# A change to a kernel

A Trainium2 kernel in raw Bass. Each change is traced through the code before it is run; then its result is given, and at the end why.

## The inputs

From the reference program:

~~~python
D_MODEL = 1024
BATCH = 1
SEQ = 512
DEPTH = 1
CTX_LEN = 256
GRID_W = 64
N_SUBLAYERS = 3
D_FF = 2816
FFN_HALF = 0.5
GLA_HEADS = 4
GLA_DK = 64
GLA_DV = 128
GLA_GATE_RANK = 16
GLA_GATE_NORMALIZER = 16.0
HGRN_HEADS = 4
HGRN_DK = 128
HGRN_DV = 128
GLA_QK = GLA_HEADS * GLA_DK
GLA_V = GLA_HEADS * GLA_DV
HGRN_K = HGRN_HEADS * HGRN_DK
HGRN_V = HGRN_HEADS * HGRN_DV
MIX_WIDTH = GLA_V + HGRN_V
IN_SPLITS = (GLA_QK, GLA_QK, GLA_V, GLA_V, GLA_GATE_RANK, GLA_GATE_RANK, HGRN_K, HGRN_K, HGRN_K, HGRN_V, HGRN_V)
IN_WIDTH = sum(IN_SPLITS)
CHUNK = 32
LN_EPS = 1e-5
NORM_EPS = 1e-6
POS_THETA = 10000.0
DN_ALPHA = (2.0 * DEPTH) ** 0.25
DN_BETA = (8.0 * DEPTH) ** -0.25
kernel_name = "hybrid_gla_hgrn2_dit_layer"
_drawn_inputs = setup_inputs
def setup_inputs(seed: int = 0) -> dict:
    key = jax.random.key(seed)
    ks = jax.random.split(key, 24)
    f32 = jnp.float32
    def w(k, shape, fan_in, scale=1.0):
        return jax.random.normal(k, shape, f32) * (scale * fan_in ** -0.5)
    def noise(k, shape, scale):
        return jax.random.normal(k, shape, f32) * scale
    n_mod = 3 * N_SUBLAYERS
    return {
        "x": jax.random.normal(ks[0], (BATCH, SEQ, D_MODEL), f32),
        "c": jax.random.normal(ks[1], (BATCH, D_MODEL), f32),
        "ctx": jax.random.normal(ks[2], (BATCH, CTX_LEN, D_MODEL), f32),
        "c_ctx": jax.random.normal(ks[3], (D_MODEL,), f32),
        "w_ada": w(ks[4], (DEPTH, D_MODEL, n_mod * D_MODEL), D_MODEL, 0.5),
        "b_ada": noise(ks[5], (DEPTH, n_mod * D_MODEL), 0.02),
        "ln_gain": 1.0 + noise(ks[6], (DEPTH, N_SUBLAYERS, D_MODEL), 0.05),
        "ln_bias": noise(ks[7], (DEPTH, N_SUBLAYERS, D_MODEL), 0.02),
        "ffn1_w_in": w(ks[8], (DEPTH, D_MODEL, 2 * D_FF), D_MODEL),
        "ffn1_w_out": w(ks[9], (DEPTH, D_FF, D_MODEL), D_FF, DN_BETA),
        "w_mix_in": w(ks[10], (DEPTH, D_MODEL, IN_WIDTH), D_MODEL),
        "gla_a2_fwd": w(ks[11], (DEPTH, GLA_GATE_RANK, GLA_QK), GLA_GATE_RANK),
        "gla_a2_bwd": w(ks[12], (DEPTH, GLA_GATE_RANK, GLA_QK), GLA_GATE_RANK),
        "gla_a_bias_fwd": noise(ks[13], (DEPTH, GLA_QK), 0.1),
        "gla_a_bias_bwd": noise(ks[14], (DEPTH, GLA_QK), 0.1),
        "hgrn_lb_logits": noise(ks[15], (2, DEPTH + 1, HGRN_K), 0.1),
        "gla_norm_gain": 1.0 + noise(ks[16], (DEPTH, GLA_DV), 0.05),
        "hgrn_norm_gain": 1.0 + noise(ks[17], (DEPTH, HGRN_DV), 0.05),
        "w_mix_out": w(ks[18], (DEPTH, MIX_WIDTH, D_MODEL), MIX_WIDTH, DN_BETA),
        "ffn2_w_in": w(ks[19], (DEPTH, D_MODEL, 2 * D_FF), D_MODEL),
        "ffn2_w_out": w(ks[20], (DEPTH, D_FF, D_MODEL), D_FF, DN_BETA),
    }
def setup_inputs(seed=0):
    import zlib
    import numpy as np
    out = dict(_drawn_inputs(seed))
    spreads = {}
    factors = {'ctx': 7.275,
     'c_ctx': 8.0,
     'b_ada': 5.222,
     'gla_a2_fwd': 3.587,
     'gla_a_bias_fwd': 8.0,
     'gla_a_bias_bwd': 8.0,
     'hgrn_lb_logits': 8.0,
     'gla_norm_gain': 8.0,
     'hgrn_norm_gain': 8.0}
    for name, (base, spread) in spreads.items():
        noise = np.random.default_rng([zlib.crc32(name.encode()), seed]).standard_normal(out[name].shape)
        drawn = base * np.exp(spread * noise) if base else spread * noise
        out[name] = jnp.asarray(drawn.astype(out[name].dtype))
    for name, factor in factors.items():
        out[name] = (out[name] * factor).astype(out[name].dtype)
    return out
~~~

## The kernel

This version passes the check below. Parts that the changes do not touch are left out, as marked.

~~~python
from contextlib import ExitStack
import concourse.bass as bass
from concourse import mybir
F32 = mybir.dt.float32
F32R = mybir.dt.float32r
I32 = mybir.dt.int32
ALU = mybir.AluOpType
ACT = mybir.ActivationFunctionType
P = 128
D = 1024
KT = D // P
FF = 2816
CTX, SEQ = 256, 512
TOK = CTX + SEQ
TT = TOK // 128
TC, TL = CTX // P, SEQ // P
# ... lines 17 to 20 left out
W = 512
# ... lines 22 to 26 left out
SLOT = 8 * 256
ADA_FIRST, ADA_BLOCKS, ADA_SLOTS = 8, 36, 6
ADA_SEQ = [0, 4, 1, 5, 2, 6, 3, 7] + list(range(8, ADA_BLOCKS))
GROUPS = [("G", 0), ("G", 1), ("H", 0), ("H", 1), ("H", 2), ("H", 3)]
# ... lines 31 to 39 left out
def weight_jobs():
    jobs = []
    def ffn(tag):
        for part, tiles in enumerate(FFN_PARTS[tag]):
# ... lines 44 to 48 left out
    jobs.append(("LR",))
    for g, (kind, _) in enumerate(GROUPS):
        jobs.extend(("mix", g, name) for name in (("q", "gate0", "k", "gate1") if kind == "G" else
                                                  ("q", "f0", "gate0", "f1")))
    jobs.extend(("early", ks) for ks in range(2))
    jobs.extend((("mo", 1, 0), ("mo", 0, 1), ("mo", 1, 1)))
    ffn("L2")
    return jobs
JOBS = weight_jobs()
JOB = {key: i for i, key in enumerate(JOBS)}
def last_out_job(key):
    tag, part, half, _ = key
# ... lines 61 to 71 stand in the diff
def ada_of(i):
    m = ADA_FIRST + ADA_JOBS.index(i) if i in ADA_JOBS else None
    return m if m is not None and m < ADA_BLOCKS else None
def counted(keys):
    return {key: i for i, key in enumerate(keys)}
def out_keys(tag):
    tiles = TC if tag == "C" else TL
    return [(tag, part, half, i) for part in range(len(FFN_PARTS[tag])) for half in range(2) for i in range(tiles)]
MERGED_ORDER = [(0, 0), (0, 1), (1, 0), (1, 1), (0, 2), (1, 2), (0, 3), (1, 3)]
Y = counted(out_keys("L1") + out_keys("C") + [("M", 0, half, i) for half, i in MERGED_ORDER] + out_keys("L2"))
LAST_TILE = {"L1": TL - 1, "C": TC - 1, "M": TL - 1, "L2": TL - 1}
YS = counted([key for key in Y if key[3] != LAST_TILE[key[0]]])
HID = counted([(tag, part, j) for tag in ("L1", "C", "L2") for part, n in enumerate(FFN_PARTS[tag]) for j in range(n)])
PRE = counted([("ctx", 0, i) for i in range(TC)] + [("lat", 1, i) for i in range(TL)]
              + [("ctx", 1, i) for i in range(TC)] + [("lat", 2, i) for i in range(TL)])
# ... lines 87 to 99 left out
GATE = counted([("lat", 0), ("ctx", 0), ("lat", 1), ("lat", 2)])
# ... lines 101 to 112 left out
def build(nc, t, out):
    with ExitStack() as ctx:
        def sb(name, shape, dt=F32, where=ctx):
            return where.enter_context(nc.sbuf_tensor(name, shape, dt))
        def sem(name):
            return ctx.enter_context(nc.semaphore(name))
# ... lines 119 to 148 left out
        with ExitStack() as s0:
            w_raw = [sb(f"w_raw{s}", [P, SLOT], F32, s0) for s in range(2)]
            w_hi = [sb(f"w_hi{s}", [P, SLOT], F32R, s0) for s in range(2)]
            w_lo = [sb(f"w_lo{s}", [P, SLOT], F32R, s0) for s in range(2)]
            gain_bias_b = sb("gain_bias_b", [P, 2, D], F32, s0)
            gate_b = sb("gate_b", [P, D], F32, s0)
            xn = sb("xn", [P, D], F32, s0)
            hfull0 = sb("hfull", [P, KT, P], F32, s0)
            with ExitStack() as s3:
# ... lines 158 to 161 left out
                with ExitStack() as s1:
                    ada_slots = [ada_block] + [sb(f"ada_block{i}", [P, KT, 256], F32, s1) for i in range(1, 4)]
                    rows = sb("rows", [P, P], F32, s1)
                    prow = sb("prow", [8, W], F32, s1)
                    pcol = sb("pcol", [P, W], F32, s1)
                    tri = sb("tri", [P, 2, P], F32, s1)
                    xnT = sb("xnT", [P, KT, SEQ], F32, s1)
                with ExitStack() as s1:
                    hid_lat = [sb(f"hid_{x}_lat", [P, 11, W], F32R, s1) for x in ("hi", "lo")]
                with ExitStack() as s1:
                    hid_ctx = [sb(f"hid_{x}_ctx", [P, 22, CTX], F32R, s1) for x in ("hi", "lo")]
                with ExitStack() as s1:
# ... lines 174 to 185 stand in the diff
        sums = small[:, 0:3 * (TL + TC)].rearrange("p (a b) -> p a b", b=3)
        mod_k = hfull0[:, :, :].rearrange("p (a b) c -> p a (b c)", a=2)
        first_row = glu[:, 0, :]
        first_xn = xn[:, :], hfull0[:, :, :].rearrange("p a b -> p (a b)")
        with ExitStack() as s2:
            v_raw, v_hi, v_lo, beside = [], [], [], []
            for kind, (dst, dt) in (("raw", (v_raw, F32)), ("hi", (v_hi, F32R)), ("lo", (v_lo, F32R))):
                for s in range(2):
                    dst.append(sb(f"half_{kind}{s}", [P, SLOT // 2], dt, s2))
                    beside.append(sb(f"beside_{kind}{s}", [P, SLOT // 2], F32, s2))
            X0, L, K, EX = (b[:, 0:TOK] for b in beside[0:4])
            CS = [b[:, TOK:TOK + CTX] for b in beside[0:2]]
            B, C = (beside[4][:, i * SEQ:(i + 1) * SEQ] for i in range(2))
# ... lines 199 to 217 left out
        ps = ctx.enter_context(nc.psum_tensor("ps", [P, 8, W], F32))
# ... lines 219 to 250 left out
        def y_bank(key):
            tag, part, half, i = key
# ... lines 253 to 287 left out
        def weights(i):
            narrow, s = JOBS[i][0] in ("mix", "early"), slot_of(i)
            raw, hi, lo = (v_raw, v_hi, v_lo) if narrow else (w_raw, w_hi, w_lo)
            if JOBS[i] == ("LR",):
                return (raw[i % 2][:, 0:KT * 32],) + tuple(x[s][:, 0:KT * 96] for x in (hi, lo))
            return tuple(x[:, 0:weight_size(i)] for x in (raw[i % 2], hi[s], lo[s]))
        def split_views(i):
            raw, hi, lo = weights(i)
            if JOBS[i] != ("LR",):
                return raw, hi, lo
            raw = raw.rearrange("p (k c) -> p k c", c=32).unsqueeze(2).to_broadcast([P, KT, 3, 32])
# ... lines 299 to 326 left out
        s_frow = sem("first_ada_rows_taken")
        s_fpair = sem("first_ada_pair_turned")
# ... lines 329 to 337 stand in the diff
        s_ada_done = sem("ada_products_done")
        s_ada_out = sem("ada_evacuated")
# ... lines 340 to 360 left out
        s_gate = sem("gate_rows_ready")
# ... lines 362 to 414 left out
        s_ms = sem("mean_squares_done")
        s_lnms = sem("log_mean_squares_ready")
# ... lines 417 to 422 stand in the diff
        s_ss = sem("silu_sigmoid_ready")
        s_gv = sem("head_gate_ready")
        s_mhi = sem("merged_hi_ready")
        s_msplit = sem("merged_split")
# ... lines 427 to 447 left out
        def _(sp):
            def load(i):
                key, s = JOBS[i], i % 2
                raw = weights(i)[0]
                if i >= 2:
                    sp.wait_ge(s_lo[slot_of(i - 2)], USES[i - 2] + 1)
                if key[0] == "V" and key[1] == 0:
                    pass
                if key[1:2] == ("in",):
# ... lines 457 to 460 left out
                    for u in range(2):
                        sp.dma_start(dst[:, :, u, :], src[:, :, u * FF + c0:u * FF + c0 + P]).then_inc(s_loaded[s], 16)
                    return
                if key[1:2] == ("out",):
                    tag, _, part, half, step = key
# ... lines 466 to 480 left out
                for a, b in ((0, mid), (mid, kk)):
                    sp.dma_start(dst[:, a:b, :], src[:, k0 + a:k0 + b, c0:c0 + width]).then_inc(s_loaded[s], 16)
# ... lines 483 to 508 left out
            for pair in range(4):
                for j in (2, 3):
                    if pair < 3:
                        sp.wait_ge(s_wlo[j - 2], pair + 1)
                    else:
                        sp.wait_ge(s_lo[slot_of(j - 2)], 1)
                    dst = weights(j)[0].rearrange("p (k u c) -> p k u c", u=2, c=P)
# ... lines 516 to 523 left out
            for i in range(4, len(JOBS)):
                key = JOBS[i]
# ... lines 526 to 532 stand in the diff
                    sp.wait_ge(s_xnew, POST["lat", 1, TL - 1] + 1)
                    gain_bias(2)
# ... lines 535 to 539 left out
        def _(pool):
# ... lines 541 to 550 left out
            def positions(i):
                pool.wait_ge(s_x[i], 16)
                pool.wait_ge(s_pcol, 16)
                nc.gpsimd.tensor_tensor(xl[:, i, W:D], xl[:, i, W:D], pcol[:, :], ALU.add).then_inc(s_pos, 1)
# ... lines 555 to 577 left out
            for ab in range(2):
                i = JOB["V", 1, ab]
                pool.wait_ge(s_lo[slot_of(i)], USES[i] + 1)
# ... lines 581 to 615 left out
        def _(act):
            def wait_done(i):
                act.wait_ge(s_done[slot_of(i)], USES[i] + 1)
            def split_hi(i):
                if i >= len(JOBS):
                    return
                s, n = slot_of(i), USES[i]
                raw, hi, _ = split_views(i)
                if i == 3:
                    act.wait_ge(s_fourth, 128)
                else:
# ... lines 627 to 632 stand in the diff
            def std_of(what, stream, s, a, b):
                act.wait_ge(s_stat, STAT[what, stream, s, b - 1] + 1)
# ... lines 635 to 661 left out
                act.wait_ge(s_mod, q + 1)
                nc.scalar.activation(h_hi[:, :, h_cols(q)], h_full(q), ACT.Copy).then_inc(s_hhi, 1)
# ... lines 664 to 670 stand in the diff
                c0, n = tokens_of(tag)
                hid_hi = hidden_of(tag)[0]
                b = 0
                for part, tiles in enumerate(FFN_PARTS[tag]):
                    for j in range(tiles):
                        i, idx = JOB[tag, "in", part, j], HID[tag, part, j]
                        if i not in (0, L2_FIRST):
                            split_hi(i + 2)
# ... lines 679 to 740 left out
            def first_weights_hi(j, pair):
                raw, hi, _ = weights(j)
# ... lines 743 to 747 left out
                nc.scalar.activation(hi[:, c], raw[:, c], ACT.Copy).then_inc(s_whi[j] if pair < 3 else s_hi[slot_of(j)], 1)
# ... lines 749 to 793 left out
            def v_tile(v, tile):
                bank = tile - TC if tile >= TC else TL + tile
                if bank == TT - 1:
                    wait_done(JOB["V", v, 1])
                else:
                    act.wait_ge(s_v, v * (TT - 1) + bank + 1)
                nc.scalar.activation(vtok[:, tile, v * W:(v + 1) * W], ps[:, bank, :], ACT.Copy).then_inc(s_vev, 1)
# ... lines 801 to 839 left out
            def decays(g, d):
# ... lines 841 to 844 left out
                nc.scalar.activation(QDEC[d][:, :], C, ACT.Exp, scale=sc).then_inc(s_eq, 1)
                nc.scalar.activation(KINV[d][:, :], C, ACT.Exp, scale=-sc).then_inc(s_ei, 1)
# ... lines 847 to 914 left out
            for g in range(len(GROUPS) - 1):
# ... lines 916 to 954 left out
                last = "gate1" if gla_next else "gate0"
# ... lines 956 to 960 left out
            g = len(GROUPS) - 1
            forget_exp(g, 1)
            split_hi(JOB["mix", g, "f1"] + 2)
# ... lines 964 to 969 left out
                merged_hi(k)
            forget_log(g, 1)
# ... lines 972 to 987 stand in the diff
            centred_std("pre", "lat", 2, 1)
# ... lines 989 to 995 stand in the diff
            centred_std("pre", "lat", 2, 2)
# ... lines 997 to 1000 left out
            ffn("L2")
# ... lines 1002 to 1005 left out
        def _(dve):
            own = [0]
            def link(ins):
                own[0] += 1
                ins.then_inc(s_own, 1)
                dve.wait_ge(s_own, own[0])
            def wait_done(i):
                dve.wait_ge(s_done[slot_of(i)], USES[i] + 1)
            def split_lo(i):
                if i >= len(JOBS):
                    return
# ... lines 1017 to 1025 stand in the diff
                ins = nc.vector.tensor_scalar(ada_row[:, :], ada_block[:, 0, :], c_cols[:, 0, 0:1], None, ALU.mult)
                for k in range(1, KT):
                    link(ins)
                    ins = nc.vector.scalar_tensor_tensor(out=ada_row[:, :], in0=ada_block[:, k, :], scalar=c_cols[:, k, 0:1],
                                                         in1=ada_row[:, :], op0=ALU.mult, op1=ALU.add)
# ... lines 1031 to 1050 left out
            def half_statistics(i, h):
                dve.wait_ge(s_yev, Y["L2", 1, h, i] + 1)
# ... lines 1053 to 1061 left out
            def normalize(stream, s, i):
                q, c, x = PRE[stream, s, i], stat_col(stream, i), x_of(stream, i)
                reciprocal_std("pre", stream, s, i)
                if q:
                    dve.wait_ge(s_turned, q - 1 if is_last(q) else q)
                else:
                    dve.wait_ge(s_fturned, TL)
                nc.vector.tensor_scalar(x_norm(q), x, mv[:, c, 0:1], rstd[:, c:c + 1], ALU.subtract, ALU.mult
                                        ).then_inc(s_xn, 1)
            def low_part(q):
                dve.wait_ge(s_hhi, q + 1)
                nc.vector.tensor_tensor(h_lo[:, :, h_cols(q)], h_full(q), h_hi[:, :, h_cols(q)].bitcast(F32),
                                        ALU.subtract).then_inc(s_h, 1)
            def post_center(stream, s, i):
                c, x = stat_col(stream, i), x_of(stream, i)
                dve.wait_ge(s_gb, 32 * (s + 1))
                link(nc.vector.scalar_tensor_tensor(out=x, in0=x, scalar=mv[:, c, 0:1], in1=gain_b[:, :],
                                                    op0=ALU.subtract, op1=ALU.mult))
            def post_scale(stream, s, i):
                c, x = stat_col(stream, i), x_of(stream, i)
                reciprocal_std("post", stream, s, i)
                nc.vector.scalar_tensor_tensor(out=x, in0=x, scalar=rstd[:, c:c + 1], in1=bias_b[:, :],
                                               op0=ALU.mult, op1=ALU.add).then_inc(s_xnew, 1)
                dve.wait_ge(s_xnew, POST[stream, s, i] + 1)
            def add_output(key, gate):
                tag, part, half, i = key
                x = x_of("ctx" if tag == "C" else "lat", i)[:, half * W:(half + 1) * W]
                bank = ps[:, y_bank(key), :]
                if key in YS:
                    dve.wait_ge(s_y, YS[key] + 1)
# ... lines 1092 to 1098 stand in the diff
                                                         accum_out=sums[:, c, half:half + 1])
                elif part == 0:
                    ins = nc.vector.scalar_tensor_tensor(out=x, in0=x, scalar=ALPHA, in1=bank, op0=ALU.mult, op1=ALU.add)
                else:
                    ins = nc.vector.tensor_tensor(x, x, bank, ALU.add)
                ins.then_inc(s_yev, 1)
            def post_mean(tag, stream, i):
                c = stat_col(stream, i)
                dve.wait_ge(s_yev, Y[tag, 0, 1, i] + 1)
                nc.vector.tensor_scalar(mv[:, c, 0:1], sums[:, c, 0:1], sums[:, c, 1:2], 1.0 / D, ALU.add, ALU.mult
                                        ).then_inc(s_stat, 1)
            def post_norm(stream, s, i):
# ... lines 1111 to 1113 left out
                nc.vector.scalar_tensor_tensor(out=x, in0=x, scalar=rstd[:, c:c + 1], in1=bias_b[:, :],
                                               op0=ALU.mult, op1=ALU.add, accum_out=sums[:, c, 2:3]).then_inc(s_xnew, 1)
                dve.wait_ge(s_xnew, POST[stream, s, i] + 1)
                nc.vector.tensor_scalar(mv[:, c, 0:1], sums[:, c, 2:3], 1.0 / D, None, ALU.mult).then_inc(s_stat, 1)
# ... lines 1118 to 1123 left out
            def ffn(tag, gate):
                c0, n = tokens_of(tag)
                hid_hi, hid_lo = hidden_of(tag)
                tiles_out = TC if tag == "C" else TL
                b = 0
                for part, tiles in enumerate(FFN_PARTS[tag]):
                    for j in range(tiles):
                        i, idx = JOB[tag, "in", part, j], HID[tag, part, j]
                        if ada_of(i) is not None and not for_latent_alone(ada_of(i)):
                            ada_out(ada_of(i))
                        if (tag, j) == ("C", 15):
# ... lines 1135 to 1140 stand in the diff
                        nc.vector.tensor_tensor(hf, ps[:, hidden_bank(tag, part, j) + 1, 0:n], hf, ALU.mult).then_inc(s_hf, 1)
                        dve.wait_ge(s_hidhi, idx + 1)
# ... lines 1143 to 1145 left out
                        if ada_of(i) is not None and for_latent_alone(ada_of(i)):
                            ada_out(ada_of(i))
                        if ada_of(i + 1) is not None:
                            ada_take(ada_of(i + 1))
                        b += 1
                    for half in range(2):
                        steps = len(OUT_STEPS[tiles])
                        for s in range(steps):
                            i = JOB[tag, "out", part, half, s]
                            if ada_of(i) is not None and not for_latent_alone(ada_of(i)):
                                ada_out(ada_of(i))
                            if s == steps - 1:
                                for tile in range(tiles_out):
                                    add_output((tag, part, half, tile), gate)
                                    if (tag, part, half) == ("L2", 1, 0):
                                        half_statistics(tile, 0)
                                    if (tag, part, half) == ("L2", 1, 1):
                                        half_statistics(tile, 1)
                                        post_center("lat", 2, tile)
                                        post_scale("lat", 2, tile)
                                if (tag, half) == ("C", 1):
# ... lines 1167 to 1172 stand in the diff
                            if ada_of(i + 1) is not None:
                                ada_take(ada_of(i + 1))
                            b += 1
            def between(tag, b):
                if tag == "L1":
# ... lines 1178 to 1181 left out
                    if b == 4:
                        normalize("ctx", 0, 0)
                    if b == 5:
                        low_part(PRE["ctx", 0, 0])
# ... lines 1186 to 1188 left out
                if tag == "C":
                    if 1 <= b <= 4:
                        if b == 1:
                            dve.wait_ge(s_yev, Y["L1", 1, 1, TL - 1] + 1)
# ... lines 1193 to 1218 left out
            def first_weights_lo(j, pair):
                raw, hi, lo = weights(j)
# ... lines 1221 to 1223 left out
                else:
                    dve.wait_ge(s_hi[slot_of(j)], USES[j] + 1)
                ins = nc.vector.tensor_tensor(lo[:, c], raw[:, c], hi[:, c].bitcast(F32), ALU.subtract)
                if pair == 3:
                    ins.then_inc(s_lo[slot_of(j)], 1)
# ... lines 1229 to 1269 left out
            raw, hi, _ = weights(0)
            nc.vector.tensor_copy(hi[:, 0:512], raw[:, 0:512]).then_inc(s_whi[0], 1)
# ... lines 1272 to 1329 left out
            def forget(g, d):
                n = GROUPS[g][1]
                dve.wait_ge(s_sig, FG[g, d] + 1)
                nc.vector.tensor_scalar(X0, X0, lb1[:, d, n:n + 1], lb[:, d, n:n + 1], ALU.mult, ALU.add).then_inc(s_f, 1)
                dve.wait_ge(s_f, FG[g, d] + 1)
                dve.wait_ge(s_tail, n2(g, d) - 1)
                nc.vector.tensor_scalar(K, X0, -1.0, 1.0, ALU.mult, ALU.add).then_inc(s_kf, 1)
# ... lines 1337 to 1347 left out
            def scans(g, d):
# ... lines 1349 to 1358 left out
                nc.vector.tensor_tensor_scan(dst, one, src, 0.0, ALU.mult, ALU.add).then_inc(s_scan, 1)
# ... lines 1360 to 1371 left out
            def decayed(g, d):
                dve.wait_ge(s_q, g + 1)
                dve.wait_ge(s_eq, n2(g, d))
                nc.vector.tensor_tensor(QDEC[d][:, :], Q[g % 2], QDEC[d][:, :], ALU.mult).then_inc(s_qdec, 1)
# ... lines 1376 to 1380 left out
                nc.vector.tensor_tensor(KINV[d][:, :], K[:, CTX:TOK], KINV[d][:, :], ALU.mult).then_inc(s_kinv, 1)
            def tails(g, d):
                dve.wait_ge(s_ex, n2(g, d))
                nc.vector.tensor_tensor(TAIL[d][:, :], K, EX, ALU.mult).then_inc(s_tail, 1)
# ... lines 1385 to 1393 left out
            def mask(g, d, hd):
                dve.wait_ge(s_att, ATT[g, d, hd] + 1)
                dve.wait_ge(s_as, hd if d else heads_of(g)[0][0])
                dve.wait_ge(s_attz, 6 if g == len(GROUPS) - 1 else 5)
# ... lines 1398 to 1422 left out
            def merged(g):
                gcol = R_GAIN if GROUPS[g][0] == "G" else R_GAIN + 1
                for hd, _, _ in heads_of(g):
# ... lines 1426 to 1432 left out
                    nc.vector.tensor_tensor(mT[:, hd, :], mT[:, hd, :], gates[hd % 4][:, :], ALU.mult).then_inc(s_m, 1)
            def hgrn_q(g):
                dve.wait_ge(s_ss, SILU[g, "q"] + 1)
                nc.vector.scalar_tensor_tensor(out=Q[g % 2], in0=Q[g % 2], scalar=128.0 ** -0.5, in1=ps[:, 2, :],
                                               op0=ALU.mult, op1=ALU.mult).then_inc(s_q, 1)
            def head_gate(g, name):
                buf = silu_buffer(g, name)
                dve.wait_ge(s_ss, SILU[g, name] + 1)
                nc.vector.tensor_tensor(buf, buf, ps[:, 2, :], ALU.mult).then_inc(s_gv, 1)
            def merged_lo(k):
                dve.wait_ge(s_mhi, k + 1)
                nc.vector.tensor_tensor(h_lo[:, k, 0:SEQ], mT[:, k, :], h_hi[:, k, 0:SEQ].bitcast(F32), ALU.subtract
                                        ).then_inc(s_msplit, 1)
# ... lines 1446 to 1456 left out
            for g in range(len(GROUPS) - 1):
# ... lines 1458 to 1514 left out
                last = "gate1" if gla_next else "gate0"
# ... lines 1516 to 1522 left out
            split_lo(JOB["mix", g, "f1"] + 2)
# ... lines 1524 to 1532 left out
            decayed(g, 1)
# ... lines 1534 to 1573 stand in the diff
        @block.tensor
        def _(pe):
# ... lines 1576 to 1579 left out
            def ready(i):
                pe.wait_ge(s_lo[slot_of(i)], USES[i] + 1)
            def project(i, width, c, m, cells, k0=0, k1=KT):
                hi, lo = (x.rearrange("p (k c) -> p k c", c=width) for x in weights(i)[1:])
                for bank, a, n, off in cells:
                    for k in range(k0, k1):
                        ins = product(ps[0:m, bank, off:off + n], hi[:, k, c:c + m], lo[:, k, c:c + m],
# ... lines 1587 to 1610 left out
            def turn(q):
                pe.wait_ge(s_xn, q + 1)
                if q and q != PRE["lat", 2, 1]:
                    pe.wait_ge(s_mod, q)
                for k in range(KT):
                    ins = nc.tensor.transpose(ps[:, turn_banks(q)[k // 4], (k % 4) * P:(k % 4 + 1) * P],
                                              x_norm(q)[:, k * P:(k + 1) * P], ident[:, :])
                ins.then_inc(s_turned, 1)
# ... lines 1619 to 1625 stand in the diff
                                           start=True, stop=True)
                ins.then_inc(s_gate_ps, 1)
            def hidden_free(tag, part, j):
                idx = HID[tag, part, j]
                if (tag, part) == ("L2", 0) and j <= 2:
                    pe.wait_ge(s_hf, idx - j)
                    pe.wait_ge(s_yev, Y[(("M", 0, 0, 1), ("M", 0, 0, 3), ("M", 0, 1, 3))[j]] + 1)
# ... lines 1633 to 1636 left out
                if j >= 2:
                    pe.wait_ge(s_hf, idx - 1)
# ... lines 1639 to 1645 stand in the diff
                hidden_free(tag, part, j)
                for u in range(2):
# ... lines 1648 to 1653 stand in the diff
                    ins.then_inc(s_done[slot_of(i)], 1)
            def out_half(tag, part, half, b):
# ... lines 1656 to 1659 left out
                n_tiles = TC if tag == "C" else TL
                for s in range(steps):
                    i = JOB[tag, "out", part, half, s]
                    k0, kk = out_k(tag, part, s)
                    hi, lo = (x.rearrange("p (k c) -> p k c", c=W) for x in weights(i)[1:])
                    ready(i)
                    for tile in range(n_tiles):
                        if s == 0:
# ... lines 1668 to 1670 left out
                            else:
                                pe.wait_ge(s_hf, base + tiles)
                                if tag != "C":
                                    pe.wait_ge(s_yev, Y[tag, part, 1, 0] - (3 if tile == 3 else 4))
                                    if tag == "L1" and part == 0 and tile == 0:
                                        pe.wait_ge(s_gate, 1)
                                    if tag == "L2" and part == 0 and tile == 2:
                                        pe.wait_ge(s_gate, 4)
# ... lines 1679 to 1684 left out
                        if tile == n_tiles - 1:
                            ins.then_inc(s_done[slot_of(i)], 1)
# ... lines 1687 to 1695 left out
            def last_half():
                part, half = 1, 1
                tiles = FFN_PARTS["L2"][part]
# ... lines 1699 to 1701 left out
                for s, tile in LAST_ORDER:
                    i = JOB["L2", "out", part, half, s]
                    k0, kk = out_k("L2", part, s)
                    hi, lo = (x.rearrange("p (k c) -> p k c", c=W) for x in weights(i)[1:])
                    ready(i)
                    if s == 0:
                        pe.wait_ge(s_yev, Y["L2", part, 1, 0] - (3 if tile == 3 else 4))
                    c = slice(tile * P, (tile + 1) * P)
                    for k in range(kk):
                        ins = product(ps[:, y_bank(("L2", part, half, tile)), :], hid_hi[:, k0 + k, c],
                                      hid_lo[:, k0 + k, c], hi[:, k, :], lo[:, k, :], k0 + k == 0, k0 + k == tiles - 1)
                    if s == len(OUT_STEPS[tiles]) - 1 and tile < TL - 1:
                        ins.then_inc(s_y, 1)
                    elif tile == TL - 1:
                        ins.then_inc(s_done[slot_of(i)], 1)
# ... lines 1717 to 1776 left out
            def first_products(j, *ks):
# ... lines 1778 to 1786 left out
                if ks[-1] == KT - 1:
                    ins.then_inc(s_done[slot_of(i)], 1)
# ... lines 1789 to 1834 left out
            for v in range(2):
                a_b = [JOB["V", v, ab] for ab in range(2)]
                for tiles in (range(TC, TT), range(TC)):
                    for ab, i in enumerate(a_b):
                        hi, lo = (x.rearrange("p (k c) -> p k c", c=W) for x in weights(i)[1:])
                        ready(i)
                        for tile in tiles:
                            bank = tile - TC if tile >= TC else TL + tile
                            if ab == 0:
# ... lines 1844 to 1847 left out
                                if v:
                                    pe.wait_ge(s_vev, bank + 1)
                                elif tile >= TC:
                                    pe.wait_ge(s_yev, Y["C", 0, bank // 2, bank % 2] + 1)
# ... lines 1852 to 1855 left out
                            if tile == TC - 1:
                                ins.then_inc(s_done[slot_of(i)], 1)
# ... lines 1858 to 1865 left out
            project(i, 96, 0, 96, [LAT, CX]).then_inc(s_done[slot_of(i)], 1)
            def dense(g, name, k0=0, k1=KT):
# ... lines 1868 to 1884 left out
                if k1 == KT:
                    ins.then_inc(s_done[slot_of(i)], 1)
# ... lines 1887 to 1896 left out
            def dense_ctx(g, name):
                i = JOB["mix", g, name]
                project(i, P, 0, P, [CX]).then_inc(s_done[slot_of(i)], 1)
# ... lines 1900 to 1907 left out
                nc.tensor.matmul(ps[:, 1, 0:CTX], a2[d][:, c], lr[:, 0:CTX], start=True, stop=True).then_inc(s_z, 1)
            def turn_tails(g, d):
# ... lines 1910 to 1917 stand in the diff
                for j in range(5):
                    if j < 2:
# ... lines 1920 to 1926 left out
            def attention(g, d, hd):
                _, p0, pn = heads_of(g)[[h[0] for h in heads_of(g)].index(hd)]
                rows_h = slice(p0, p0 + pn)
                bank = att_bank(g, hd)
# ... lines 1931 to 1935 left out
                else:
                    pe.wait_ge(s_am, max(ATT[g, d, hd] - (1 if GROUPS[g][0] == "G" else 0), 0))
# ... lines 1938 to 1966 left out
            def updates(g, d):
                pe.wait_ge(s_kt, n2(g, d))
                for j in range(5):
                    slot = 0 if j < 2 else j - 1
# ... lines 1971 to 1976 left out
            def readout_states(g, d):
                last = heads_of(g)[-1][0]
                pe.wait_ge(s_S, n2(g, d))
                pe.wait_ge(s_qst, n2(g, d))
                if d == 0:
                    pe.wait_ge(s_on, max(last - 1, 0) if last < 4 else last)
# ... lines 1983 to 2065 left out
            def merged_product(key, tiles):
                i = JOB[key]
                half, k0, n = (0, 2 * key[1], 2) if key[0] == "early" else (key[1], 4 * key[2], 4)
                hi, lo = (x.rearrange("p (k c) -> p k c", c=W) for x in weights(i)[1:])
                ready(i)
                for tile in tiles:
                    bank = y_bank(("M", 0, half, tile))
                    for k in range(n):
                        pe.wait_ge(s_msplit, k0 + k + 1)
                        c = slice(tile * P, (tile + 1) * P)
                        ins = product(ps[:, bank, :], h_hi[:, k0 + k, c], h_lo[:, k0 + k, c], hi[:, k, :], lo[:, k, :],
                                      k0 + k == 0, k0 + k == KT - 1)
                    if tile == TL - 1:
                        ins.then_inc(s_done[slot_of(i)], 1)
                    elif k0 + n == KT:
                        ins.then_inc(s_y, 1)
            g = len(GROUPS) - 1
# ... lines 2083 to 2086 left out
            merged_product(("early", 0), (0, 1))
            updates(g, 0)
            pe.wait_ge(s_gv, KT)
            pe.wait_ge(s_lnms, KT - 1)
# ... lines 2091 to 2097 stand in the diff
            updates(g, 1)
            readout_inside(g, hd)
            readout_states(g, 1)
            merged_product(("mo", 1, 0), (0,))
            mean_squares(g)
# ... lines 2103 to 2120 stand in the diff
            for j in range(3):
                hidden("L2", 0, j, 256, 256)
            ffn("L2")
# ... lines 2124 to 2166 left out
~~~

## The check

Each version is built for the chip and then run in the instruction-level simulator with its race detector on. The run must end, and the outputs must be finite and agree with the reference within bounds. A version can fail by a data race, a semaphore race, a deadlock, NaN or inf, wrong values, a read of memory that it has not written, or a refusal by the build. The simulator fills memory that was never written with NaN and refuses most reads of bytes that still belong to an earlier tile.

## Change 1, to the kernel above

~~~diff
--- before.py
+++ after.py
@@ -61,11 +61,15 @@
     return JOB["mo", half, 1] if tag == "M" else JOB[tag, "out", part, half, len(OUT_STEPS[FFN_PARTS[tag][part]]) - 1]
 L2_FIRST = JOB["L2", "in", 0, 0]
 def slot_of(i):
-    return i % 2 if i < L2_FIRST else (2, L2_FIRST % 2, (L2_FIRST + 1) % 2)[(i - L2_FIRST) % 3]
+    if i < L2_FIRST:
+        return 2 if JOBS[i] == ("mo", 1, 1) else i % 2
+    return ((L2_FIRST + 1) % 2, L2_FIRST % 2, 2)[(i - L2_FIRST - 1) % 3] if i > L2_FIRST else 3
 USES = [sum(slot_of(j) == slot_of(i) for j in range(i)) for i in range(len(JOBS))]
 L1_JOBS = [i for i, key in enumerate(JOBS) if key[0] == "L1"]
 def for_latent_alone(m):
     return m >= 20
+def gated(i):
+    return i < len(JOBS) and JOBS[i][:4] == ("L2", "out", 1, 1)
 def ends_a_half(key):
     return key[1] == "out" and key[4] == len(OUT_STEPS[FFN_PARTS[key[0]][key[2]]]) - 1
 ADA_JOBS = [i for n, i in enumerate(L1_JOBS) if n >= 2 and not ends_a_half(JOBS[i - 1])]
@@ -174,12 +178,15 @@
                     between_h = [sb(f"h_full{i}", [P, KT, P], F32, s1) for i in range(1, TL)]
                     between_xn = sb("xn_other", [P, D], F32, s1)
                     between_sq = sb("x_squares", [P, D], F32, s1)
+                    w_hi3, w_lo3 = (sb(f"w_{x}3", [P, SLOT], F32R, s1) for x in ("hi", "lo"))
                 with ExitStack() as s1:
                     hid_last = [sb(f"hid_{x}_last", [P, 11, W], F32R, s1) for x in ("hi", "lo")]
             with ExitStack() as s3:
                 w_hi.append(sb("w_hi2", [P, SLOT], F32R, s3))
                 sb("glu_place", [P, 2, W], F32, s3)
                 w_lo.append(sb("w_lo2", [P, SLOT], F32R, s3))
+        w_hi.append(w_hi3)
+        w_lo.append(w_lo3)
         gain_b, bias_b = gain_bias_b[:, 0, :], gain_bias_b[:, 1, :]
         for block in (xc, gain_bias_b):
             ada_slots.append(block[:, :, :].rearrange("p a (b c) -> p (a b) c", c=256))
@@ -329,9 +336,9 @@
         s_fout = sem("first_ada_pair_evacuated")
         s_hk = sem("first_h_tile_ready")
         s_loaded = [sem(f"slot{s}_loaded") for s in range(2)]
-        s_hi = [sem(f"slot{s}_hi_ready") for s in range(3)]
-        s_lo = [sem(f"slot{s}_lo_ready") for s in range(3)]
-        s_done = [sem(f"slot{s}_products_done") for s in range(3)]
+        s_hi = [sem(f"slot{s}_hi_ready") for s in range(4)]
+        s_lo = [sem(f"slot{s}_lo_ready") for s in range(4)]
+        s_done = [sem(f"slot{s}_products_done") for s in range(4)]
         s_sum = sem("centred_squares_summed")
         s_ada_first = [sem(f"ada_slot{i}_loaded") for i in range(ADA_SLOTS)]
         s_ada_loaded = sem("ada_loaded")
@@ -417,6 +424,7 @@
         s_rinv = sem("inverse_rms_ready")
         s_on = sem("readout_scaled")
         s_m = sem("merged_ready")
+        s_gated = sem("last_half_weights_gated")
         s_se = sem("silu_exp_ready")
         s_sc = sem("silu_exp_plus_one_ready")
         s_sl = sem("silu_log_ready")
@@ -526,7 +534,7 @@
                 if waits_for_tails(i):
                     sp.wait_ge(s_ex, n2(len(GROUPS) - 1, 1))
                 load(i)
-                if key == ("mo", 0, 1):
+                if key == ("mo", 1, 1):
                     sp.wait_ge(s_o, ATT[len(GROUPS) - 1, 0, KT - 1] + 1)
                     gain_bias(1)
                 if key == ("L2", "in", 0, 6):
@@ -627,6 +635,8 @@
                     act.wait_ge(s_loaded[i % 2], 32 * (i // 2 - 1))
                 if n:
                     act.wait_ge(s_done[s], n)
+                if gated(i):
+                    act.wait_ge(s_gated, JOBS[i][4] + 1)
                 if waits_for_tails(i):
                     act.wait_ge(s_tailu, n2(len(GROUPS) - 1, 1))
                 nc.scalar.activation(hi, raw, ACT.Copy).then_inc(s_hi[s], 1)
@@ -664,7 +674,7 @@
             def gate_rows(n, tiles_before):
                 act.wait_ge(s_gate_ps, n + 1)
                 act.wait_ge(s_yev, tiles_before)
-                b = (5, 5, 4, 6)[n]
+                b = (5, 5, 6, 6)[n]
                 nc.scalar.activation(gate_b[:, :].rearrange("p (a b) -> p a b", b=W), ps[:, b:b + 2, :], ACT.Copy,
                                      scale=1.0 if n == 2 else 0.5).then_inc(s_gate, 1)
             def ffn(tag):
@@ -972,16 +982,17 @@
             decays(g, 1)
             for k in range(4, 7):
                 merged_hi(k)
-            gate_rows(2, Y["C", 0, 1, TC - 1] + 1)
-            split_hi(JOB["early", 0] + 2)
             take_tails(g, 1)
-            split_hi(JOB["early", 1] + 2)
+            split_hi(JOB["mo", 1, 0])
+            split_hi(JOB["mo", 0, 1])
             squares(g)
             inverse_rms(g)
             merged_hi(7)
+            act.wait_ge(s_msplit, 4)
+            split_hi(JOB["mo", 1, 1])
+            gate_rows(2, Y["C", 0, 1, TC - 1] + 1)
             nc.scalar.preload_act_table_set("sqrt_and_others")
-            split_hi(JOB["mo", 1, 0] + 2)
-            split_hi(JOB["mo", 0, 1] + 2)
+            split_hi(L2_FIRST)
             centred_std("post", "lat", 1, 0)
             centred_std("post", "lat", 1, 1)
             centred_std("pre", "lat", 2, 0)
@@ -989,7 +1000,7 @@
             for i in range(2):
                 modulate(PRE["lat", 2, i])
                 high_part(PRE["lat", 2, i])
-            split_hi(JOB["mo", 1, 1] + 2)
+            split_hi(L2_FIRST + 1)
             centred_std("post", "lat", 1, 2)
             centred_std("post", "lat", 1, 3)
             split_hi(L2_FIRST + 2)
@@ -1017,9 +1028,19 @@
                 s, n = slot_of(i), USES[i]
                 raw, hi, lo = split_views(i)
                 dve.wait_ge(s_hi[s], n + 1)
+                if gated(i):
+                    dve.wait_ge(s_gated, JOBS[i][4] + 1)
                 if waits_for_tails(i):
                     dve.wait_ge(s_tailu, n2(len(GROUPS) - 1, 1))
                 nc.vector.tensor_tensor(lo, raw, hi.bitcast(F32), ALU.subtract).then_inc(s_lo[s], 1)
+            def gate_weights(i):
+                if not gated(i):
+                    return
+                raw = weights(i)[0].rearrange("p (k c) -> p k c", c=W)
+                dve.wait_ge(s_loaded[i % 2], 32 * (i // 2 - 1))
+                dve.wait_ge(s_gate, GATE["lat", 2] + 1)
+                gate = gate_b[:, W:2 * W].unsqueeze(1).to_broadcast([P, raw.shape[1], W])
+                nc.vector.tensor_tensor(raw, raw, gate, ALU.mult).then_inc(s_gated, 1)
             def ada_sums(m):
                 dve.wait_ge(s_ada_loaded, 16 * (m - ADA_FIRST + 1))
                 dve.wait_ge(s_silu_c, 1)
@@ -1092,7 +1113,8 @@
                 else:
                     wait_done(last_out_job(key))
                 dve.wait_ge(s_gate, GATE[gate] + 1)
-                link(nc.vector.tensor_tensor(bank, bank, gate_b[:, half * W:(half + 1) * W], ALU.mult))
+                if key[:3] != ("L2", 1, 1):
+                    link(nc.vector.tensor_tensor(bank, bank, gate_b[:, half * W:(half + 1) * W], ALU.mult))
                 if tag in ("C", "M"):
                     c = stat_col("ctx" if tag == "C" else "lat", i)
                     ins = nc.vector.scalar_tensor_tensor(out=x, in0=x, scalar=ALPHA, in1=bank, op0=ALU.mult, op1=ALU.add,
@@ -1135,6 +1157,7 @@
                             normalize("lat", 1, 0)
                         if i not in (0, L2_FIRST):
                             split_lo(i + 2)
+                        gate_weights(i + 3)
                         wait_done(i)
                         dve.wait_ge(s_silu, idx + 1)
                         hf = glu[:, j % 2, 0:n]
@@ -1167,6 +1190,7 @@
                                     for tile in range(tiles_out):
                                         post_mean("C", "ctx", tile)
                             split_lo(i + 2)
+                            gate_weights(i + 3)
                             between(tag, b)
                             if ada_of(i) is not None and for_latent_alone(ada_of(i)):
                                 ada_out(ada_of(i))
@@ -1534,40 +1558,41 @@
             tails(g, 1)
             for k in range(4, 7):
                 merged_lo(k)
-            split_lo(JOB["early", 0] + 2)
             mask(g, 1, hd)
             both_directions(g, hd)
             states(g, 1)
-            split_lo(JOB["early", 1] + 2)
+            split_lo(JOB["mo", 1, 0])
+            split_lo(JOB["mo", 0, 1])
             merged(g)
             merged_lo(7)
+            dve.wait_ge(s_msplit, KT)
+            split_lo(JOB["mo", 1, 1])
             scale_of(2)
             gate = ("lat", 1)
-            split_lo(JOB["mo", 1, 0] + 2)
             add_output(("M", 0, 0, 0), gate)
             add_output(("M", 0, 0, 1), gate)
-            split_lo(JOB["mo", 0, 1] + 2)
+            split_lo(L2_FIRST)
             for i in range(2):
                 add_output(("M", 0, 1, i), gate)
                 post_mean("M", "lat", i)
             for i in range(2):
                 post_norm("lat", 1, i)
             normalize("lat", 2, 0)
+            normalize("lat", 2, 1)
             add_output(("M", 0, 0, 2), gate)
-            normalize("lat", 2, 1)
             add_output(("M", 0, 1, 2), gate)
             post_mean("M", "lat", 2)
+            low_part(PRE["lat", 2, 0])
             add_output(("M", 0, 0, 3), gate)
-            low_part(PRE["lat", 2, 0])
+            low_part(PRE["lat", 2, 1])
             add_output(("M", 0, 1, 3), gate)
             post_mean("M", "lat", 3)
-            low_part(PRE["lat", 2, 1])
-            split_lo(JOB["mo", 1, 1] + 2)
+            split_lo(L2_FIRST + 1)
             for i in range(2, TL):
                 post_norm("lat", 1, i)
-            split_lo(L2_FIRST + 2)
             normalize("lat", 2, 2)
             normalize("lat", 2, 3)
+            split_lo(L2_FIRST + 2)
             low_part(PRE["lat", 2, 2])
             low_part(PRE["lat", 2, 3])
             ffn("L2", ("lat", 2))
@@ -1619,7 +1644,7 @@
             def gate_rows(n, blocks):
                 s, v = ((0, 0), (0, 1), (1, 0), (2, 0))[n]
                 pe.wait_ge(s_ada_out, blocks - ADA_FIRST)
-                b = (5, 5, 4, 6)[n]
+                b = (5, 5, 6, 6)[n]
                 for k in range(KT):
                     column = mods[:, (3 * s + 2) * KT + k, v:v + 1].to_broadcast([P, P])
                     ins = nc.tensor.matmul(ps[:, b + k // 4, (k % 4) * P:(k % 4 + 1) * P], column, ident[:, :],
@@ -1639,7 +1664,7 @@
                     return
                 pe.wait_ge(s_hf, idx - j)
                 pe.wait_ge(s_yev, Y[tag, part, 0, 0] if j else max(Y[tag, part, 0, 0] - TL, 0))
-            def hidden(tag, part, j, a, n, last=True):
+            def hidden(tag, part, j, a, n, last=True, middle=None):
                 i = JOB[tag, "in", part, j]
                 c0 = tokens_of(tag)[0]
                 ready(i)
@@ -1648,6 +1673,8 @@
                     ins = project(i, 256, u * P, P, [(hidden_bank(tag, part, j) + u, c0 + a, n, a)])
                     if u == 0 and ada_of(i) is not None:
                         ada(ada_of(i))
+                    if u == 0 and middle is not None:
+                        turn(middle)
                 if ada_of(i) is not None:
                     ada_turn(ada_of(i))
                 if last:
@@ -1910,8 +1937,6 @@
                 pe.wait_ge(s_tailu, n2(g, d))
                 pe.wait_ge(s_kt, n2(g, d) - 1)
                 pe.wait_ge(s_S, n2(g, d) - 1)
-                if (g, d) == (len(GROUPS) - 1, 1):
-                    pe.wait_ge(s_gate, 3)
                 pe.wait_ge(s_am, ATT[g, d, heads_of(g)[0][0]])
                 if g and GROUPS[g - 1][0] == "G" and d == 0:
                     pe.wait_ge(s_lnms, heads_of(g - 1)[-1][0] + 1)
@@ -2091,7 +2116,6 @@
             merged_product(("early", 0), (2, 3))
             merged_product(("early", 1), (0, 1, 2))
             readout_states(g, 0)
-            gate_rows(2, 24)
             merged_product(("early", 1), (3,))
             turn_tails(g, 1)
             attention(g, 1, hd)
@@ -2103,18 +2127,21 @@
             pe.wait_ge(s_S, 2 * len(GROUPS))
             merged_product(("mo", 1, 0), (1,))
             pe.wait_ge(s_lnms, KT)
-            merged_product(("mo", 1, 0), (2,))
             pe.wait_ge(s_on, KT)
-            merged_product(("mo", 1, 0), (3,))
-            for half, i in MERGED_ORDER[:-1]:
+            gate_rows(2, 24)
+            for half, i in MERGED_ORDER[:4]:
                 merged_product(("mo", half, 1), (i,))
+            pe.wait_ge(s_gate, 3)
+            merged_product(("mo", 1, 0), (2, 3))
+            merged_product(("mo", 0, 1), (2,))
             turn(PRE["lat", 2, 0])
+            merged_product(("mo", 1, 1), (2,))
+            turn(PRE["lat", 2, 1])
+            merged_product(("mo", 0, 1), (3,))
             merged_product(("mo", 1, 1), (3,))
-            turn(PRE["lat", 2, 1])
             pe.wait_ge(s_h, PRE["lat", 2, 1] + 1)
             hidden("L2", 0, 0, 0, 256, False)
-            turn(PRE["lat", 2, 2])
-            hidden("L2", 0, 1, 0, 256, False)
+            hidden("L2", 0, 1, 0, 256, False, PRE["lat", 2, 2])
             turn(PRE["lat", 2, 3])
             hidden("L2", 0, 2, 0, 256, False)
             pe.wait_ge(s_h, PRE["lat", 2, TL - 1] + 1)
~~~

### Trace

1. Hunks in order.
- `slot_of`: write L = L2_FIRST. mo11 (L-1) takes slot 2, L slot 3, then L+1, L+2, L+3 take (L+1)%2, L%2, 2. `gated` is new.
- Allocation: `w_hi3`, `w_lo3`, 8192 B per partition each, beside `between_*`.
- Four `s_hi/s_lo/s_done`; new `s_gated`.
- SP: `gain_bias(1)` follows the load of mo11.
- ACT: gated wait in `split_hi`; gate rows 2 in banks 6,7; splits reordered.
- DVE: gated wait in `split_lo`; `gate_weights` scales raw; `add_output` drops the product for ("L2",1,1); tail reordered.
- PE: gate banks; `hidden(middle=)`; `s_gate` wait leaves `turn_tails`; merged products reordered.

2. Space. `between_h` is 3*4096, `between_xn` and `between_sq` 8192, the new pair 16384: 36864 B. The sibling `hid_last` takes 2*22528 = 45056 B, so the peak does not grow.

3. Overlap of slot 3 with hidden tensors. From the common base, `w_hi3` is 20480..28672 and `w_lo3` 28672..36864. If L2 uses `hid_last`, `hid_lo` rows 0 to 6 and `hid_hi` row 10 lie there. Does a hidden write hit weights L while PE reads them? Slot 3 serves only job L. DVE does `wait_done(i)` before forming `hf` of j=0, and the hidden parts follow `s_hf`. PE increments `s_done[3]` on the last product of L (the second `hidden(0,0,256,256)`). Ordered.

4. Slot counts. mo10 (L-3) has slot (L+1)%2 and mo01 (L-2) slot L%2. L+1 therefore waits for mo10's done, L+2 for mo01's, L+3 for mo11's. `USES` is computed from `slot_of`, so counts agree; slots 2 and 3 start with n=0. Raw remains i%2: load(L+1) waits `s_lo[2]>=1`, load(L+2) `s_lo[3]>=1`, load(L+3) the low part of L+1. No raw buffer is overwritten unread. `ffn` skips i=L and splits L+3 at L+1, so L+1 and L+2 must be split by hand, and both are.

5. Early overwrite of mix tensors. mo11 high goes to `w_hi2` after ACT's `merged_hi(7)` and `s_msplit>=4`. Formerly slot 2's first write followed split_hi(mo11), whose done wait on mo10 carried the same four low parts. The low part follows an explicit `s_msplit>=KT`. Slot 3's high part follows `s_gate_ps>=3`, which PE raises after `s_on>=KT`, `s_lnms>=KT` and all readouts; `s_m` has reached 8 by `merged_hi(7)`. PE, ACT and DVE readers of readouts, squares and gates are finished. The one possible later reader is `merged_lo` of `mT`; the placement of `mT` in the s2 stack is left out. The old protection of 4 for `w_hi2` and the need for KT on `w_lo2` fit an `mT` below the s1 base, but this is not shown.

6. Cycle around mo10 and mo01? DVE splits them low after `states(g, 1)`. PE reaches mo10 tile 0 only after `turn_tails`, `updates(g, 1)` and `readout_states(g, 1)`, so the states do not need mo10. ACT splits them high after `take_tails`, which needs `turn_tails` and the `updates(g, 0)` before it. Their done waits are on early0 and early1, finished before `turn_tails`. SP loads them after the low parts of early0 and early1. `squares` follows on ACT, then PE's `mean_squares`, then DVE's `merged`. No cycle.

7. Gate rows 2. PE writes banks 6,7 after `s_S`, `s_lnms`, `s_on`. ACT copies them; DVE's `add_output` waits `s_gate>=3`. PE runs MERGED_ORDER[:4] meanwhile, then waits `s_gate>=3` before mo10 tiles 2,3. `y_bank` is left out. `hidden_free` frees j=0,1,2 on M(0,1), M(0,3), M(1,3), which fits bank = 4*half + tile: first four products in 0,1,4,5 and half 1 tiles 2,3 in 6,7. The Trainium skill's PSUM page makes a different-engine access to one bank and quadrant a collision; the two PE/ACT uses of 6,7 are ordered. The removed wait in `turn_tails` protected the old banks 4,5, which now hold no gate rows.

8. `s_y` order. M keys excluding tile 3 are (0,0),(0,1),(1,0),(1,1),(0,2),(1,2). PE's completed half products come in just that order; mo10 adds no `s_y`. Tile 3 of mo01 and mo11 raises done, which `last_out_job` waits on. DVE consumes (0,2),(1,2),(0,3),(1,3), matching Y.

9. Turns. PRE lat 2 begins at q=8. DVE normalizes 8 and then 9 before M(0,2). Could normalize(9) block? It needs `s_turned` 8 or 9; turn(8) needs only xn 9 and precedes mo11 tile 2, so either value arrives. Is the bank of turn(9) free? xn>=10 no longer implies M(0,0,2) is evacuated, but does imply the first four are. Formerly xn>=10 left M(0,3), M(1,2), M(1,3) pending too. With the pairs of step 7, 2,3 and 6,7 were both impossible for turn(9), leaving 0,1 or 4,5, both covered by the first four adds. `turn_banks` itself is left out.

10. `turn(10)` between u=0 and u=1 of hidden j=1. It needs xn 11: DVE must do low_part(8), low_part(9), split_lo(L+1), post norms, normalize(2). ACT's split_hi(L+1) needs mo10 done, already passed; split_hi(L+2) needs mo01 done and raw freed by `s_lo[3]`, both passed. Neither needs the end of hidden j=1. normalize(3), even if waiting turned 11, gets it from this turn, and split_lo(L+2) then precedes PE's j=2. No deadlock. Banks 2,3 for turn(10) would have collided in the old order as well, where hidden j=1 followed it with no modulation wait.

11. Gated weights. The last N-3, N-2, N-1 jobs are ("L2","out",1,1,s), assuming three steps; `gate_weights(i+3)` runs after job i for each. For N-3 it runs after split_lo(N-4); raw is reloaded once `s_lo` of N-5 is there, already issued earlier on DVE. The loaded wait is 32*(i//2-1), the same as ACT's. ACT waits `s_gated>=step+1` before the high copy, DVE the same before the low subtraction, so both parts see scaled raw. The gate is `GATE["lat",2]+1`=4, raised by gate rows 3 before L2 outputs.

12. Legality and arithmetic. The gate is [P,k,W] with step 0, raw [P,k,W] in place, fp32 in SBUF, both inputs at partition 0. Columns W:2W are half 1, and scaling weight columns equals scaling the output; the hi/lo split comes after it. Only ("L2",1,1) skips the bank product, while ("L2",1,0) and part 0 keep it. The removed `link` was also a self wait; x half 1 from part 0 is ordered through `s_y` or done, since PE's `last_half` waited on `s_yev` four below Y["L2",1,1,0] or later.

13. `gain_bias(1)` after load(mo11): that load needs the low part of mo10, and load(L) follows it. `s_o` is complete before `merged` finishes, and `post_center`-type reads come much later. No loop.

14. Weighing. No certain fault was met. The riskiest new access is ACT's write of `w_hi3` at the end of the mix phase, closed by `s_gate_ps` after `pe.wait_ge(s_on, KT)` except for the unseen place of `mT`; next is turn(9)'s bank, closed by the first four adds before `normalize("lat", 2, 0)`. The forecast is a pass, with a race the likeliest alternative.

Verdict before the run: it passes the check (chance of passing: 77 in 100).

### Result

The version passed the check.

## Why change 1 passed

A near version deadlocked:

~~~text
DeadlockException: Deadlock detected!
simulate(): machine quiescent with 6 timeline(s) still parked — deadlock:
  Core 0: DVE waits for SP, SP waits for DVE.
  Core 0: DVE is stuck at I-4499 (EventSemaphore, just before kernel.py:1043): slot1_loaded (Sem142) is 2080 and must be >= 2144. SP I-520 (DMACopy, kernel.py:490) would add 16, but SP is stuck at it; 1 more instruction would add to it. What has yet to be added would bring it only to 2112.
  Core 0: SP is stuck at I-520 (DMACopy, kernel.py:490): slot1_lo_ready (Sem148) is 60 and must be >= 61. DVE I-4503 (TensorTensor, kernel.py:1035) would add 1, but comes 3 instructions after I-4499, where DVE is stuck.
[cut]
~~~

From that version to this one:

~~~diff
--- before.py
+++ after.py
@@ -1038,5 +1038,5 @@
                     return
                 raw = weights(i)[0].rearrange("p (k c) -> p k c", c=W)
-                dve.wait_ge(s_loaded[i % 2], 32 * (i // 2) + 32)
+                dve.wait_ge(s_loaded[i % 2], 32 * (i // 2 - 1))
                 dve.wait_ge(s_gate, GATE["lat", 2] + 1)
                 gate = gate_b[:, W:2 * W].unsqueeze(1).to_broadcast([P, raw.shape[1], W])
~~~

The easiest break is the new wait in `gate_weights`, which stands in front of DVE's own low split. The raw buffers are shared by parity: `load(i)` waits for `s_lo[slot_of(i - 2)]`. So DVE may ask only for loads up to job i. From job 4 on, each load adds 2 × 16 = 32 to `s_loaded[i % 2]`, giving 32 × (i//2 − 1) after job i, which is the printed `32 * (i // 2 - 1)`.

The near version asks `32 * (i // 2) + 32`, 64 more, or two further loads of that parity. Its message fits: 2144 gives i//2 = 66, and on `slot1_loaded` i = 133. The right target is 32 × 65 = 2080, exactly the value reached. SP, loading the next odd job, waits for `slot1_lo_ready` 61. DVE I-4503 would add that, three instructions after the stuck I-4499. Even the loads still to come reach only 2112, so the count was unreachable as well as circular.

The deciding rule comes from the code and the message: the threshold must equal what the loads up to job i add, because the next load waits for this job's low split.

The trace in hindsight. The forecast was right. Step 11 holds the deciding place: it gives "32*(i//2-1), the same as ACT's" and notes that both splits wait for `s_gated`, but rests on ACT's line instead of summing the increments; the sum confirms it. One clause of step 9 is false: `turn(8)` does not need only xn 9, since `turn` also waits for `s_mod` to reach 8; that count belongs to the earlier tiles, so the step's conclusion stands. Steps 5, 7, 9 and 10 lean on left-out lines: the place of `mT`, `y_bank`, `turn_banks`; step 11 assumes three output steps. The pass settles, for the simulator only, that the `w_hi3` write and the banks of the moved turns raise no race there. On a chip: not run.

To carry over. When a new instruction waits on a load counter ahead of the step that frees the buffer, sum the increments up to that job and check that the threshold asks for no later load.
